# A change to a kernel

A Trainium2 kernel in raw Bass. Each change is traced through the code before it is run; then its result is given, and at the end why.

## The inputs

From the reference program:

~~~python
D_MODEL = 1024
BATCH = 1
SEQ = 256
DEPTH = 2
HEAD_DIM = 64
HG_HEADS = 4
HG_WIDTH = HG_HEADS * HEAD_DIM
HG_CHUNK = 64
ATT_HEADS = 8
ATT_KV_HEADS = 2
ATT_WIDTH = ATT_HEADS * HEAD_DIM
ATT_KV_WIDTH = ATT_KV_HEADS * HEAD_DIM
WINDOW = 128
ROPE_THETA = 10000.0
SG_GROUPS = 4
SG_WIDTH = SG_GROUPS * HEAD_DIM
SG_CHUNK = 128
MIX_WIDTH = HG_WIDTH + ATT_WIDTH + SG_WIDTH
IN_SPLITS = (HG_WIDTH, HG_WIDTH, HG_WIDTH, HG_WIDTH,
             ATT_WIDTH, ATT_KV_WIDTH, ATT_KV_WIDTH,
             SG_WIDTH, SG_WIDTH)
IN_WIDTH = sum(IN_SPLITS)
D_FF = 2816
PLE_DIM = 256
N_NORMS = 8
EPS = 1e-6
MASK_VALUE = -1e30
LB_FLOOR = 1e-30
N_META = 16
N_A_LAYERS = DEPTH // 2
N_B_LAYERS = DEPTH - N_A_LAYERS
CONV_W = 3
N_HEADS = 8
QK_NOPE_DIM = 128
QK_ROPE_DIM = 64
V_DIM = 128
Q_RANK = 384
KV_RANK = 256
Q_BLOCK = 128
N_GROUPS = 8
EXPERTS_PER_GROUP = 8
N_EXPERTS = N_GROUPS * EXPERTS_PER_GROUP
TOP_K_IN_GROUP = 2
D_EXPERT = 256
EXPERT_BLOCK = 128
NORM_EPS = 1e-6
def setup_inputs(seed=0):
    out = dict(first_inputs(seed))
    for name, value in second_inputs(seed + 1).items():
        if name != "x":
            out[name + "_2"] = value
    return out
def setup_inputs(seed=0):
    import zlib
    import numpy as np
    out = dict(_drawn_inputs(seed))
    spreads = {}
    factors = {'attn_sinks': 4.041,
     'norm_mix_g_2': 3.59,
     'norm_ffn_g_2': 3.805,
     'kv_norm_g_2': 8.0,
     'ckv_norm_g_2': 8.0,
     'cq_norm_g_2': 8.0,
     'final_norm_g_2': 2.827}
    for name, (base, spread) in spreads.items():
        noise = np.random.default_rng([zlib.crc32(name.encode()), seed]).standard_normal(out[name].shape)
        drawn = base * np.exp(spread * noise) if base else spread * noise
        out[name] = __import__('jax').numpy.asarray(drawn.astype(out[name].dtype))
    for name, factor in factors.items():
        out[name] = (out[name] * factor).astype(out[name].dtype)
    return out
~~~

## The kernel

This version passes the check below. Parts that the changes do not touch are left out, as marked.

~~~python
from contextlib import ExitStack
import numpy as np
import concourse.bass as bass
from concourse import mybir
F32 = mybir.dt.float32
I32 = mybir.dt.int32
ALU = mybir.AluOpType
ACT = mybir.ActivationFunctionType
AX = mybir.AxisListType
P = 128
D = 1024
KD = D // P
SEQ = 256
DEPTH = 2
META = 16
T2 = META + SEQ
EPS = 1e-6
SLOTS = 4
UNIT = 6144
# ... lines 20 to 23 left out
HD = 64
LN_FLOOR = float(np.log(np.float32(1e-30)))
NG = 8
NE = 64
# ... lines 28 to 33 left out
Q_RANK = 384
KV_RANK = 256
ROPE2 = 64
NH2 = 8
# ... lines 38 to 43 left out
def const_table():
    p = np.arange(P)[:, None].astype(np.float64)
    c = np.arange(P)[None, :].astype(np.float64)
    parts, at, n = [], {}, 0
# ... lines 48 to 50 left out
        at[name] = (n, a.shape[1])
# ... lines 52 to 88 left out
def expert_parts(gate, up, down):
# ... lines 90 to 92 left out
    dn = down.reshape(layers, experts, 2, P, D).transpose(0, 1, 3, 2, 4).reshape(layers, experts, 1, P, PART)
    return np.ascontiguousarray(np.concatenate([gu, dn], 2))
def w_out_rows(w):
    heads = w[:, 256:768].reshape(DEPTH, 2, 4, HD, D).transpose(0, 2, 1, 3, 4).reshape(DEPTH, 512, D)
# ... lines 97 to 111 stand in the diff
    ang = (np.arange(T2, dtype=np.float32)[None, :] * inv[np.arange(P) % 32][:, None]).astype(np.float32).astype(np.float64)
    sign = np.where(np.arange(P) % ROPE2 < 32, -1.0, 1.0)[:, None]
    return np.concatenate([np.cos(ang), np.sin(ang) * sign], 1).astype(np.float32)
def row_starts(shapes):
    at, n = {}, 0
    for name in ROWS2:
        at[name] = n
# ... lines 119 to 156 left out
        self.attT_ready = sem("attT_ready")
# ... lines 158 to 160 left out
        self.roped = sem("roped")
        self.qk_turned = sem("qk_turned")
# ... lines 163 to 187 left out
        self.conv_ready = sem("conv_ready")
        self.h2_half = sem("h2_half")
# ... lines 190 to 194 left out
        self.out_done = sem("out_done")
        self.strips_done = sem("strips_done")
        self.strips_copied = sem("strips_copied")
        self.const2_loaded = sem("const2_loaded")
        self.final_loaded = sem("final_loaded")
        self.mla_down_done = sem("mla_down_done")
# ... lines 201 to 203 left out
        self.mla_copied = sem("mla_copied")
        self.mla_products = sem("mla_products")
        self.mla_roped = sem("mla_roped")
# ... lines 207 to 213 left out
        self.mla_masked = sem("mla_masked")
# ... lines 215 to 234 left out
def build(nc, A, out):
    ctx = ExitStack()
    with ctx:
        def sb(name, shape, dt=F32):
            return ctx.enter_context(nc.sbuf_tensor(name, shape, dt))
        S = Semaphores(lambda name: ctx.enter_context(nc.semaphore(name)))
        S_mla = [ctx.enter_context(nc.semaphore(f"mla_loaded{i}")) for i in range(5)]
        unit_loaded = [ctx.enter_context(nc.semaphore(f"unit_loaded{i}")) for i in range(SLOTS)]
        unit_free = [ctx.enter_context(nc.semaphore(f"unit_free{i}")) for i in range(SLOTS)]
        ring = sb("ring", [P, SLOTS, UNIT])
        h = sb("h", [P, 3, D])
        xn = sb("xn", [P, 3, D])
        xT = sb("xT", [P, KD, T2])
# ... lines 248 to 252 left out
        arena = sb("arena", [P, ARENA])
        PS = ctx.enter_context(nc.psum_tensor("PS", [P, 8, 512], F32))
# ... lines 255 to 257 left out
        def cst(name):
            o, n = CONST_AT[name]
            return const2[:, o:o + n] if name in SECOND else const[:, o:o + n]
# ... lines 261 to 289 left out
        def take(at, shape):
            n = int(np.prod(shape))
            assert at + n <= ARENA, (at, shape)
            v = arena[:, at:at + n]
            if len(shape) == 2:
                v = v.rearrange("p (a b) -> p a b", a=shape[0])
            elif len(shape) == 3:
                v = v.rearrange("p (a b c) -> p a b c", a=shape[0], b=shape[1])
            elif len(shape) == 4:
                v = v.rearrange("p (a b c d) -> p a b c d", a=shape[0], b=shape[1], c=shape[2])
            return v
# ... lines 301 to 329 left out
        def xcol(t):
            return slice(META + P * t, META + P * (t + 1)) if t < 2 else slice(0, META)
# ... lines 332 to 382 left out
        def tile2(v):
            return v.rearrange("p (a b) -> p a b", a=2)
        def slot_w(slot, k, w):
            return ring[:, slot, 0:k * w].rearrange("p (k w) -> p k w", k=k)
# ... lines 387 to 395 left out
        def several(name, n):
            return [[ctx.enter_context(nc.semaphore(f"moe{i}_{name}{j}")) for j in range(n)] for i in range(DEPTH)]
        slot_free = several("slot_free", SLOTS)
# ... lines 399 to 404 left out
        convT = take(2180, [KD, T2])
        rb3, rb3sq = arena[:, 4400:4400 + T2], arena[:, 4672:4672 + T2]
        diag3 = take(4944, [3, P])
        strips = take(5328, [2, 512])
        conv_out_a = take(6352, [10, 512])
        conv_out_b = rowsf[:, 1024:4096].rearrange("p (k n) -> p k n", k=6)
        def conv_out(n, k):
            if n == 0:
                return conv_out_a[:, k, :]
            return conv_out_a[:, 8 + k, :] if k < 2 else conv_out_b[:, k - 2, :]
        wr = take(11704, [KD, NG + NE])
# ... lines 416 to 444 left out
        rope_rows_ = take(0, [2, T2])
        rsb, ksb, qsb = [arena[:, 544 + T2 * i:544 + T2 * (i + 1)] for i in range(3)]
        latsq = take(1360, [5, T2])
        ropetmp = take(2720, [2, 2, T2])
        ckvT = take(3808, [2, T2])
        cqT = take(4352, [3, T2])
        krT = arena[:, 5296:5296 + T2]
        qrT = take(5568, [NH2 // 2, T2])
        val = take(6656, [3, NH2 * P])
        diagm = take(9728, [3, P])
        knT, qnT = xT2, xT
        prob = [take(544 * i, [2, T2]) for i in range(4)]
# ... lines 457 to 467 stand in the diff
            return v.rearrange("p (h k) -> p h k", k=META)
        def mla_weights(sp, groups):
            def load(n, dst, src, pieces):
                w = src.shape[1] // pieces
                for i in range(pieces):
# ... lines 473 to 484 stand in the diff
                    sp.dma_start(slot_w(n, KD, 512)[:, a:a + 4], wo[:, a:a + 4, 512 * n:512 * (n + 1)]).then_inc(S_mla[4], 16)
        MLA_LOADS = [2, 2, 2, 3, 4]
        def mla_spread(pe, n):
# ... lines 488 to 500 left out
        def mla_pe(pe):
            mm = nc.tensor.matmul
            for t in range(2):
# ... lines 504 to 520 stand in the diff
                    mla_spread(pe, 1)
            pe.wait_ge(S_mla[1], 16 * MLA_LOADS[1])
            down(dq, xT, 0, 4)
# ... lines 524 to 528 left out
            item = 0
            def bank_of():
                nonlocal item
                if item >= 4:
                    pe.wait_ge(S.mla_copied, item - 3)
                item += 1
                return (item - 1) % 4
            pe.wait_ge(S.mla_latents, 2)
            pe.wait_ge(S_mla[2], 16 * MLA_LOADS[2])
# ... lines 538 to 545 left out
            for t in range(3):
                w = META if t == 2 else P
                for hf in range(2):
                    b = bank_of()
                    for k in range(2):
                        last = mm(PS[0:w, b, :], lhsT=ckvT[:, k, xcol(t)], rhs=ukv[:, k, 4 * hf:4 * hf + 4, P:2 * P],
                                  start=k == 0, stop=k == 1)
# ... lines 553 to 591 stand in the diff
                pe.wait_ge(S.xn_ready, PROBS0 + s + 1)
                if p is None:
                    for hd in range(NH2):
                        c = slice(hd * META, (hd + 1) * META)
                        last = nc.tensor.transpose(PS[0:META, b, c], prob_meta[:, c], ident[0:META, 0:META])
                else:
                    for i in range(2):
                        for c in keys(t)[1]:
                            ck = META if c == 2 else P
                            last = nc.tensor.transpose(PS[0:ck, b + i, c * P:(c + 1) * P], prob[s % 4][:, i, xcol(c)], ident)
                last.then_inc(S.mla_probs_turned, 1)
            def outputs(s):
# ... lines 604 to 609 left out
                else:
                    pieces = keys(t)[1]
                    for i in range(2):
                        hd = 2 * p + i
                        for n_, c in enumerate(pieces):
                            ck = META if c == 2 else P
# ... lines 616 to 642 stand in the diff
            for u, (t, n) in enumerate(((0, 0), (0, 1), (1, 0), (1, 1))):
                act.wait_ge(S.h2T_vec, H2T_VEC[2] + u + 1)
                h2_copied(2, u + 1, t, n, 4 + u, cols("norm_mix_g_2", 8, 8))
            for u, (t, n) in enumerate(((0, 0), (0, 1), (1, 0), (1, 1))):
                h2_square(2, u + 1, t, n)
# ... lines 648 to 663 stand in the diff
                for hf in range(2):
# ... lines 665 to 672 stand in the diff
                if p is None:
                    a_.activation(prob_meta, prob_meta, ACT.Exp).then_inc(S.mla_probs, 1)
                    return
                nk = keys(t)[0]
                for i in range(2):
                    last = a_.activation(prob[s % 4][:, i, 0:nk], prob[s % 4][:, i, 0:nk], ACT.Exp,
                                         bias=sneg[:, b + i:b + i + 1], accum_out=ssum[:, b + i:b + i + 1])
                last.then_inc(S.mla_probs, 1)
            def probs_copied(s):
                (t, p), b = STEPS[s], bank_set(s)
                act.wait_ge(S.mla_probs_turned, s + 1)
                if p is None:
                    a_.activation(probT_meta, PS[0:META, b, 0:NH2 * META], ACT.Copy).then_inc(S.mla_probsT, 1)
                    return
                nx = len(keys(t)[1]) - 1
                a_.activation(probT[s % 4][:, :, 0:nx, :], PS[:, b:b + 2, 0:nx * P].rearrange("p i (c q) -> p i c q", q=P), ACT.Copy)
                a_.activation(probT[s % 4][0:META, :, 2, :], PS[0:META, b:b + 2, 2 * P:3 * P], ACT.Copy).then_inc(S.mla_probsT, 1)
            def outputs_copied(s):
                (t, p), b = STEPS[s], bank_set(s)
                act.wait_ge(S.mla_pv, s + 1)
                if p is None:
                    a_.activation(xT[:, :, 0:META], meta_heads(PS[:, b + 1, 0:NH2 * META]), ACT.Copy).then_inc(S.attT_ready, 1)
# ... lines 695 to 706 stand in the diff
            v_, settle = nc.vector, dve.drain
            kv_gain = cols("kv_norm_g_2", 8)
            for u, (t, n) in enumerate(((0, 0), (0, 1), (1, 0), (1, 1))):
# ... lines 710 to 722 left out
            def latent_rstd(n, width, r):
# ... lines 724 to 726 left out
                dve.drain().then_inc(S.ms_ready, 1)
                dve.wait_ge(S.rstd_ready, r + 1)
            v_.tensor_scalar(eps_ms, ms[:, 0:3], EPS, None, ALU.mult)
# ... lines 730 to 738 stand in the diff
            v_.tensor_tensor(krT, krT, rsb, ALU.mult)
            latent_rstd(2, KV_RANK, 31)
            diagonal()
# ... lines 742 to 747 left out
            diagonal()
            spread(5, qsb)
            settle()
# ... lines 751 to 761 stand in the diff
            def masked(s):
                (t, p), b, c = STEPS[s], bank_set(s), 2 * (s % 4)
                dve.wait_ge(S.mla_scores, s + 1)
# ... lines 765 to 776 left out
                nk = keys(t)[0]
# ... lines 778 to 784 left out
            def scaled(s):
# ... lines 786 to 795 left out
                    return
                nk = keys(t)[0]
                pv = prob[s % 4][:, :, 0:nk]
# ... lines 799 to 810 stand in the diff
                v = ring[:, i, :].rearrange("p (s k f) -> p s k f", s=3, k=KD)
                load(16, i, [(v[:, s], bcu[:, :, s * D + 256 * i:s * D + 256 * (i + 1)]) for s in range(3)])
            w = A["conv_w_out_2"][0].rearrange("(k p) f -> p k f", p=P)
            sp.wait_ge(S.h_upd, 9)
            for a, b in ((0, 3), (3, 6), (6, 8)):
                sp.dma_start(conv_out_a[:, a:b], w[:, a:b, 0:512]).then_inc(S.final_loaded, 16)
            sp.dma_start(conv_out_a[:, 8:10], w[:, 0:2, 512:1024]).then_inc(S.final_loaded, 16)
            for a, b in ((2, 5), (5, 8)):
                sp.dma_start(conv_out_b[:, a - 2:b - 2], w[:, a:b, 512:1024]).then_inc(S.final_loaded, 16)
# ... lines 820 to 822 left out
        def experts(sp, i):
            def part(e, j, n):
                src = A["expert_parts"][i][e]
                return sp.dma_start(ring[:, j, PART * n:PART * (n + 1)], src[:, n].rearrange("o p w -> p (o w)"))
            def gate_up(e, j, half):
                part(e, j, half).then_inc(gu_loaded[i][half], 16)
            def down(e, j):
                part(e, j, 2).then_inc(M[i].dn_loaded, 16)
            for pair in ((0, 1), (2, 3)) if i == 0 else ((2, 3), (0, 1)):
                for j in pair:
                    sp.wait_ge(slot_free[i][j], 1)
# ... lines 834 to 838 left out
            sp.wait_ge(M[i].routed, 1)
# ... lines 840 to 855 left out
        H2_HALF = {1: 0, 2: 5, 3: 10, 4: 15}
# ... lines 857 to 859 left out
        def h2_copied(b, turned_at, t, n, bank, gain):
            act = nc.scalar
            act.wait_ge(S.h2_turned, H2_TURNED[b] + turned_at)
            for k in range(4):
                last = act.activation(xT[:, 4 * n + k, xcol(t)], PS[:, bank, k * P:(k + 1) * P], ACT.Copy,
                                      scale=gain[:, 4 * n + k:4 * n + k + 1])
            last.then_inc(S.h2T_act, 1)
        def h2_square(b, half_at, t, n):
            act = nc.scalar
            if half_at is not None:
                act.wait_ge(S.h2_half, H2_HALF[b] + half_at)
            pr, c = (META, slice(0, D)) if t == 2 else (P, slice(512 * n, 512 * n + 512))
            return act.activation(xn[0:pr, t, c], h[0:pr, t, c], ACT.Square, scale=1.0 / 32, accum_out=ssq[0:pr, n, t:t + 1])
        def meta_copied(dve, b, turned_at, bank, outs):
            dve.wait_ge(S.h2_turned, H2_TURNED[b] + turned_at)
            for dst, gain in outs:
                last = nc.vector.tensor_tensor(dst[:, :, 0:META], PS[:, bank, 0:KD * META].rearrange("p (k w) -> p k w", w=META),
                                               gain.unsqueeze(2).to_broadcast([P, KD, META]), ALU.mult)
            last.then_inc(S.h2T_vec, 1)
        def last_quarter(dve, b, turned_at, gain):
            dve.wait_ge(S.h2_turned, H2_TURNED[b] + turned_at)
            nc.vector.tensor_tensor(xT[:, 4:8, xcol(1)], PS[:, 3, :].rearrange("p (k w) -> p k w", w=P),
                                    gain[:, 4:8].unsqueeze(2).to_broadcast([P, 4, P]), ALU.mult).then_inc(S.h2T_vec, 1)
# ... lines 883 to 886 left out
        def h2_turn(b, t, n, bank, half_at):
            pe = nc.tensor
            if b:
                pe.wait_ge(S.h2_half, H2_HALF[b] + half_at)
            if t == 2:
                for k in range(KD):
                    last = pe.transpose(PS[:, bank, k * META:(k + 1) * META], h[0:META, 2, k * P:(k + 1) * P], ident[0:META, 0:META])
            else:
# ... lines 895 to 942 stand in the diff
            pe.wait_ge(S.h2T_vec, H2T_VEC[b] + 1)
            logits(2)
            pe.wait_ge(S.h2T_act, H2T_ACT[b] + 3)
# ... lines 946 to 949 left out
        def out_act(act, i, gain):
            b = 2 * i + 1
            act.wait_ge(S.strips_done, 4 * i + 4)
            nc.scalar.activation(strips, PS[:, 4:6, :], ACT.Copy).then_inc(S.strips_copied, 1)
# ... lines 954 to 977 stand in the diff
            act.dma_start(const2, A["const_table2"]).then_inc(S.const2_loaded, 16)
            router_loads(act, 0)
            gain = cols("norm_mix_g_2", 8)
# ... lines 981 to 990 left out
            for t in range(2):
                act.wait_ge(S.h2_half, H2_HALF[4] + t + 1)
                a_.activation(xn[:, t, :], h[:, t, :], ACT.Square, scale=1.0 / 32, accum_out=ssq[:, 0, t:t + 1]).then_inc(S.h2_sq, 1)
        def router_loads(act, i):
            with nc.allow_non_contiguous_dma(reason="short rows"):
                act.dma_start(wr[:, :, 0:NG], A["w_grp_2"][i].rearrange("(k p) f -> p k f", p=P)).then_inc(M[i].router_loaded, 16)
                act.dma_start(gk, A["norm_ffn_g_2"][i].rearrange("(p k) -> p k", k=KD)).then_inc(M[i].router_loaded, 16)
            act.dma_start(wr[:, :, NG:], A["w_exp_2"][i].rearrange("(k p) f -> p k f", p=P)).then_inc(M[i].router_loaded, 16)
        def moe_act(act, i, r):
# ... lines 1000 to 1002 left out
            act.drain()
# ... lines 1004 to 1026 left out
        def second_vec(dve, rstd):
            v_, settle = nc.vector, dve.drain
            v_.memset(zp[:, :, 0:2], 0.0)
            gain = cols("norm_mix_g_2", 8)
# ... lines 1031 to 1067 left out
        def moe_vec(dve, i, r):
# ... lines 1069 to 1107 left out
            tmp = e1.rearrange("p t (e g) -> p t e g", e=8)
# ... lines 1109 to 1244 left out
            for t, banks in ((0, 6), (1, 0), (2, 2))[0:3 - i]:
# ... lines 1246 to 1250 left out
                else:
                    w = META if t == 2 else P
                    v_.tensor_tensor(tile2(h[0:w, t, :]), tile2(h[0:w, t, :]), PS[0:w, banks:banks + 2, :],
                                     ALU.add).then_inc(S.h2_half, 1)
        def second_pe(pe, loaded, dense):
# ... lines 1256 to 1262 left out
            for x in range(KD):
                slot, j, b = x // 2, x % 2, x % 2
# ... lines 1265 to 1267 left out
                if x >= 2:
                    pe.wait_ge(S.conv_ready, x - 1)
# ... lines 1270 to 1277 left out
                            spread_ = mm(PS[:, 7, xcol(t)], lhsT=cst("ones")[0:r, :], rhs=diag3[0:r, t, 0:r], start=True, stop=True)
                        spread_.then_inc(S.r_done, 1)
                last.then_inc(S.conv_products, 1)
                if j == 1:
# ... lines 1282 to 1291 stand in the diff
            for k in range(kk):
                last = nc.tensor.matmul(PS[0:rows_, bank, at:at + width], lhsT=src[:, k, xcol(t)], rhs=w[:, k, 0:width],
                                        start=k == 0, stop=k == kk - 1)
# ... lines 1295 to 1381 left out
        def _(sp):
# ... lines 1383 to 1385 left out
            def load(use, slot, parts):
                assert len(parts) == 3
                sp.wait_ge(unit_free[slot], use + 1)
                for dst, src in parts:
                    sp.dma_start(dst, src).then_inc(unit_loaded[slot], 16)
# ... lines 1391 to 1393 left out
            def kparts(slot, w, c0, n, splits=(0, 3, 6, 8)):
                dst = slot_w(slot, KD, n)
                src = w.rearrange("o (k p) f -> p (o k) f", p=P)
# ... lines 1397 to 1404 left out
            def ffn(l, u0, gu, down):
                gu, down = A[gu][bass.ds(l, 1)], A[down][bass.ds(l, 1)]
# ... lines 1407 to 1483 left out
        def _(act):
# ... lines 1485 to 1517 left out
            def mixer(l):
# ... lines 1519 to 1533 left out
                def exps(i):
                    act.wait_ge(S.scores_ready, 3 * l + i + 1)
                    h0, st = (0, (sneg, ssink, ssum, sden)) if i < 2 else (4, None)
                    if i:
                        st = (stats1[1], stats1[2], stats1[3], stats1[4])
                    neg, sink, total, den = st
                    n = 8 if i == 0 else 4
                    for hd in range(n):
                        c = slice(h0 + hd, h0 + hd + 1)
                        a_.activation(probs[i][:, hd, :], probs[i][:, hd, :], ACT.Exp, bias=neg[:, c], accum_out=total[:, c])
                    a_.activation(den[:, h0:h0 + n], sink[:, h0:h0 + n], ACT.Exp).then_inc(S.probs_ready, 1)
                def probs_copied(i):
                    act.wait_ge(S.probs_turned, 3 * l + i + 1)
                    b = (0, 5, 0)[i]
                    a_.activation(pT_[i].rearrange("p j q -> p (j q)") if i == 0 else pT_[i].rearrange("p j c q -> p (j c q)"),
                                  PS[:, b:b + 2, :].rearrange("p a b -> p (a b)"), ACT.Copy).then_inc(S.probsT_ready, 1)
# ... lines 1550 to 1633 left out
            for name in ROWS2:
# ... lines 1635 to 1637 left out
                src = ap.rearrange(f"{dims} (k c) -> ({dims} k) c", c=P) if dims else ap.rearrange("(k c) -> k c", c=P)
# ... lines 1639 to 1659 left out
        def _(dve):
# ... lines 1661 to 1669 left out
            def post(l, i, n0, factor, src, made=None):
# ... lines 1671 to 1673 left out
                def half(v, u):
# ... lines 1675 to 1736 left out
            def mixer(l):
# ... lines 1738 to 1829 left out
                def scaled(i):
                    n, h0, w = ((8, 0, P), (4, 0, 2 * P), (4, 4, 2 * P))[i]
                    total, den, inv = (ssum, sden, srden) if i == 0 else stats1[3:6]
                    hs = slice(h0, h0 + n)
                    dve.wait_ge(S.probs_ready, 3 * l + i + 1)
                    v_.tensor_tensor(inv[:, hs], total[:, hs], den[:, hs], ALU.add)
                    settle()
                    v_.reciprocal(inv[:, hs], inv[:, hs])
                    settle()
                    v_.tensor_tensor(probs[i], probs[i], inv[:, hs].unsqueeze(2).to_broadcast([P, n, w]),
                                     ALU.mult).then_inc(S.probs_scaled, 1)
# ... lines 1841 to 1905 left out
            def ple(l):
                dve.wait_ge(S.proj_done, l + 1)
                def half(u):
# ... lines 1909 to 1948 left out
        def _(pe):
# ... lines 1950 to 1968 left out
            def ffn(l, m, u0, n, with_p=False):
                def gate_up(f, local):
                    unit = u0 + local // 2
                    slot = unit % SLOTS
# ... lines 1973 to 1983 left out
                def down_part(local, t, n, first=False, final=False):
                    slot, j = (u0 + local // 2) % SLOTS, local % 2
# ... lines 1986 to 1989 left out
                def down(f, local, first=False):
# ... lines 1991 to 2027 left out
            def mixer(l):
# ... lines 2029 to 2089 left out
                def scores(i):
# ... lines 2091 to 2094 left out
                    nk = P if i == 0 else 2 * P
                    qs = slice(0, P) if i == 0 else slice(P, 2 * P)
                    for n in range(8 if i == 0 else 4):
                        g, j = (n % 2, n // 2) if i == 0 else (i - 1, n)
                        r = slice(64 * g, 64 * g + 64)
                        at = 4 * g + j if i == 0 else j
# ... lines 2101 to 2103 left out
                def probs_turn(i):
                    pe.wait_ge(S.probs_scaled, 3 * l + i + 1)
                    b = (0, 5, 0)[i]
                    p = probs[i].rearrange("p h k -> p (h k)")
                    for n in range(8):
                        last = nc.tensor.transpose(PS[:, b + n // 4, (n % 4) * P:(n % 4 + 1) * P], p[:, n * P:(n + 1) * P], ident)
                    last.then_inc(S.probs_turned, 1)
# ... lines 2111 to 2279 left out
~~~

## The check

Each version is built for the chip and then run in the instruction-level simulator with its race detector on. The run must end, and the outputs must be finite and agree with the reference within bounds. A version can fail by a data race, a semaphore race, a deadlock, NaN or inf, wrong values, a read of memory that it has not written, or a refusal by the build. The simulator fills memory that was never written with NaN and refuses most reads of bytes that still belong to an earlier tile.

## Change 1, to the kernel above

~~~diff
--- before.py
+++ after.py
@@ -97,15 +97,11 @@
     return np.ascontiguousarray(np.concatenate([w[:, 0:256], heads, w[:, 768:1024]], 1))
 def by_partition(w, k):
     return np.ascontiguousarray(w.reshape(k, P, -1).transpose(1, 0, 2).reshape(P, -1))
-def swapped(w):
-    half = w.shape[-1] // 2
-    return np.concatenate([w[..., half:], w[..., :half]], -1)
 def mla_parts(dkv, dq, ukv, uq):
     rope = dkv[:, KV_RANK:]
-    down = np.concatenate([dkv[:, :KV_RANK], rope, rope, swapped(rope), swapped(rope)], 1)
+    down = np.concatenate([dkv[:, :KV_RANK], rope, rope], 1)
     heads = uq.reshape(Q_RANK, NH2, P + ROPE2)
-    ropes = heads[:, :, P:]
-    up = np.concatenate([x.reshape(Q_RANK, -1) for x in (heads[:, :, :P], ropes, swapped(ropes))], 1)
+    up = np.concatenate([x.reshape(Q_RANK, -1) for x in (heads[:, :, :P], heads[:, :, P:])], 1)
     return by_partition(down, KD), by_partition(dq, KD), by_partition(ukv, 2), by_partition(up, 3)
 def rope_rows():
     inv = np.float32(10000.0) ** (-np.arange(0, ROPE2, 2, dtype=np.float32) / np.float32(ROPE2))
@@ -457,11 +453,12 @@
         probT = [take(2176 + 768 * i, [2, 3, P]) for i in range(4)]
         eps_ms = small[:, 192:195]
         mtop, msum = stats1[0], stats1[1]
-        STEPS = [(2, None)] + [(t, p) for t in range(2) for p in range(4)]
+        STEPS = [(t, p) for t in range(2) for p in range(4)]
+        STEPS.insert(7, (2, None))
         NS = len(STEPS)
         PROBS0, OUT0, PAIR0 = 2 * DEPTH, 2 * DEPTH, 3 * DEPTH
         def bank_set(s):
-            return 2 * ((s + 3) % 4)
+            return 2 * (s % 2 if s < 4 else (s - 2) % 3)
         def keys(t):
             return {0: (META + P, [0, 2]), 1: (T2, [0, 1, 2])}[t]
         def meta_heads(v):
@@ -473,12 +470,12 @@
                     sp.dma_start(dst[:, w * i:w * (i + 1)], src[:, w * i:w * (i + 1)]).then_inc(S_mla[n], 16)
             for half in range(2):
                 sp.wait_ge(gu_used[0][half], groups * GROUP)
-            load(0, ring[:, 0, 0:4096], A["mla_dkv"], 2)
+            load(0, ring[:, 0, 0:3072], A["mla_dkv"], 2)
             load(1, ring[:, 1, 0:3072], A["mla_dq"], 2)
             load(2, ring[:, 2, 0:4096], A["mla_ukv"], 2)
             sp.wait_ge(M[0].dn_used, groups * 2 * GROUP)
-            load(3, ring[:, 3, :], A["mla_uq"], 3)
-            sp.wait_ge(S.mla_down_done, 7)
+            load(3, ring[:, 3, 0:4608], A["mla_uq"], 3)
+            sp.wait_ge(S.mla_down_done, 6)
             wo = A["w_o_2"][0].rearrange("(k p) f -> p k f", p=P)
             for n in range(2):
                 for a in (0, 4):
@@ -504,17 +501,17 @@
                 for n in range(2):
                     h2_turn(2, t, n, 4 + 2 * t + n, 2 * t + n + 1)
             h2_turn(2, 2, 0, 3, 5)
-            dkv = ring[:, 0, 0:4096].rearrange("p (k f) -> p k f", k=KD)
+            dkv = ring[:, 0, 0:3072].rearrange("p (k f) -> p k f", k=KD)
             dq = ring[:, 1, 0:3072].rearrange("p (k f) -> p k f", k=KD)
             ukv = ring[:, 2, 0:4096].rearrange("p (k h f) -> p k h f", k=2, h=NH2)
-            uq = ring[:, 3, :].rearrange("p (k f) -> p k f", k=3)
+            uq = ring[:, 3, 0:4608].rearrange("p (k f) -> p k f", k=3)
             def down(w, src, m, bank):
                 for k in range(KD):
                     last = mm(PS[:, bank, 0:T2], lhsT=w[:, k, m * P:(m + 1) * P], rhs=src[:, k, :], start=k == 0, stop=k == KD - 1)
                 last.then_inc(S.mla_down_done, 1)
             pe.wait_ge(S_mla[0], 16 * MLA_LOADS[0])
             pe.wait_ge(S.h2T_vec, H2T_VEC[2] + 5)
-            for m in range(4):
+            for m in range(3):
                 down(dkv, xT2, m, m)
                 if m == 1:
                     pe.wait_ge(S.h2T_act, H2T_ACT[2] + 4)
@@ -553,39 +550,48 @@
                     last.then_inc(S.mla_products, 1)
             pe.wait_ge(S.mla_latents, 3)
             pe.wait_ge(S_mla[3], 16 * MLA_LOADS[3])
-            for pair in range(NH2 // 2):
+            pe.drain().then_inc(slot_free[1][2], 1)
+            def q_rope(pair):
                 if pair >= 2:
                     pe.wait_ge(S.mla_roped, pair - 1)
-                for turn in range(2):
-                    c0 = D + 512 * turn + pair * P
-                    for k in range(3):
-                        last = mm(PS[:, 4 + 2 * (pair % 2) + turn, 0:T2], lhsT=uq[:, k, c0:c0 + P], rhs=cqT[:, k, :],
-                                  start=k == 0, stop=k == 2)
+                for k in range(3):
+                    last = mm(PS[:, 6 + pair % 2, 0:T2], lhsT=uq[:, k, D + pair * P:D + (pair + 1) * P], rhs=cqT[:, k, :],
+                              start=k == 0, stop=k == 2)
                 last.then_inc(S.qk_turned, 1)
-            for hd in range(NH2):
-                b = bank_of()
+            def q_head(hd):
+                if hd >= 2:
+                    pe.wait_ge(S.mla_copied, KV_ITEMS + hd - 1)
                 for k in range(3):
-                    last = mm(PS[:, b, 0:T2], lhsT=uq[:, k, hd * P:(hd + 1) * P], rhs=cqT[:, k, :], start=k == 0, stop=k == 2)
+                    last = mm(PS[:, 4 + hd % 2, 0:T2], lhsT=uq[:, k, hd * P:(hd + 1) * P], rhs=cqT[:, k, :], start=k == 0, stop=k == 2)
                 last.then_inc(S.mla_products, 1)
-            assert item == MLA_ITEMS
-            for slot in (2, 3):
-                pe.drain().then_inc(slot_free[1][slot], 1)
-            pe.wait_ge(S.mla_copied, MLA_ITEMS)
-            pe.wait_ge(S.mla_roped, NH2 // 2)
+            def queries(pair):
+                q_rope(pair)
+                q_head(2 * pair)
+                q_head(2 * pair + 1)
             def scores(s):
                 (t, p), b = STEPS[s], bank_set(s)
-                if s >= 4:
-                    pe.wait_ge(S.attT_ready, OUT0 + s - 3)
-                for i in range(NH2 if p is None else 2):
-                    hd = i if p is None else 2 * p + i
-                    r = slice(64 * (hd % 2), 64 * (hd % 2) + 64)
-                    if p is None:
-                        nk, o = META, PS[0:META, b + hd % 2, hd // 2 * META:(hd // 2 + 1) * META]
-                    else:
-                        nk = keys(t)[0]
-                        o = PS[:, b + i, 0:nk]
-                    mm(o, lhsT=qnT[:, hd, xcol(t)], rhs=knT[:, hd, 0:nk], start=True, stop=False)
-                    last = mm(o, lhsT=qrT[r, hd // 2, xcol(t)], rhs=krT[r, 0:nk], start=False, stop=True)
+                if s < 4:
+                    pe.wait_ge(S.mla_copied, KV_ITEMS + 2 * s + 2)
+                    pe.wait_ge(S.mla_roped, s + 1)
+                if s in (2, 3):
+                    pe.wait_ge(S.attT_ready, OUT0 + s - 1)
+                elif s == 4:
+                    pe.wait_ge(S.mla_copied, MLA_ITEMS)
+                elif s > 4:
+                    pe.wait_ge(S.attT_ready, OUT0 + s - 2)
+                if p is None:
+                    for hd in range(NH2):
+                        r = slice(64 * (hd % 2), 64 * (hd % 2) + 64)
+                        o = PS[0:META, b + hd % 2, hd // 2 * META:(hd // 2 + 1) * META]
+                        mm(o, lhsT=qnT[:, hd, xcol(t)], rhs=knT[:, hd, 0:META], start=True, stop=False)
+                        last = mm(o, lhsT=qrT[r, hd // 2, xcol(t)], rhs=krT[r, 0:META], start=False, stop=True)
+                else:
+                    nk = keys(t)[0]
+                    for i in range(2):
+                        mm(PS[:, b + i, 0:nk], lhsT=qnT[:, 2 * p + i, xcol(t)], rhs=knT[:, 2 * p + i, 0:nk], start=True, stop=False)
+                    for i in range(2):
+                        r = slice(64 * i, 64 * i + 64)
+                        last = mm(PS[:, b + i, 0:nk], lhsT=qrT[r, p, xcol(t)], rhs=krT[r, 0:nk], start=False, stop=True)
                 last.then_inc(S.mla_scores, 1)
             def probs_turn(s):
                 (t, p), b = STEPS[s], bank_set(s)
@@ -616,27 +622,63 @@
                             last = mm(PS[:, b, i * P:(i + 1) * P], lhsT=val[0:ck, c, hd * P:(hd + 1) * P],
                                       rhs=probT[s % 4][0:ck, i, c, :], start=n_ == 0, stop=n_ == len(pieces) - 1)
                 last.then_inc(S.mla_pv, 1)
-            def projected(n):
-                pe.wait_ge(S_mla[4], 16 * MLA_LOADS[4])
-                pe.wait_ge(S.attT_ready, OUT0 + 6)
-                for k in range(KD):
-                    last = mm(PS[:, n, :], lhsT=xT[:, k, xcol(0)], rhs=slot_w(n, KD, 512)[:, k, :], start=k == 0, stop=k == KD - 1)
-                last.then_inc(S.out_done, 1)
-            for s in range(3):
-                scores(s)
-            for s in range(NS):
-                if s:
-                    outputs(s - 1)
+            def projected(t, n, pair):
+                pe.wait_ge(S.attT_ready, OUT0 + STEPS.index((t, pair)) + 1)
+                if pair == 0:
+                    if t == 0:
+                        pe.wait_ge(S_mla[4], 16 * MLA_LOADS[4])
+                        pe.wait_ge(S.mla_roped, NH2 // 2)
+                    else:
+                        pe.wait_ge(S.h2_half, H2_HALF[3] + n + 1)
+                for k in (2 * pair, 2 * pair + 1):
+                    last = mm(PS[:, 6 + n, :], lhsT=xT[:, k, xcol(t)], rhs=slot_w(n, KD, 512)[:, k, :], start=k == 0, stop=k == KD - 1)
+                if pair == 3:
+                    last.then_inc(S.out_done, 1)
+            queries(0)
+            queries(1)
+            scores(0)
+            queries(2)
+            scores(1)
+            probs_turn(0)
+            q_rope(3)
+            q_head(6)
+            outputs(0)
+            q_head(7)
+            pe.drain().then_inc(slot_free[1][3], 1)
+            probs_turn(1)
+            scores(2)
+            for s in range(2, 6):
+                projected(0, 0, s - 2)
+                outputs(s - 1)
+                projected(0, 1, s - 2)
+                scores(s + 1)
                 probs_turn(s)
-                if s + 3 < NS:
-                    scores(s + 3)
-                if s >= 6 and s < 8:
-                    projected(s - 6)
-            outputs(NS - 1)
-            pe.wait_ge(S.attT_ready, OUT0 + NS)
-        MLA_ITEMS = 2 * NH2 + 6
-        prob_meta = prob[0][0:META, :, :].rearrange("p a b -> p (a b)")[:, 0:NH2 * META]
-        probT_meta = probT[0][0:META, 0, 0, :]
+            for s in (6, 7):
+                projected(1, 0, s - 6)
+                outputs(s - 1)
+                projected(1, 1, s - 6)
+                scores(s + 1)
+                probs_turn(s)
+            for n in range(2):
+                projected(1, n, 2)
+            outputs(7)
+            for n in range(2):
+                h2_turn(3, 0, n, 2 + n, n + 1)
+            probs_turn(8)
+            pe.wait_ge(S.attT_ready, OUT0 + 8)
+            meta_strips(xT, lambda n, k: slot_w(n, KD, 512)[:, k, :])
+            outputs(8)
+            projected(1, 0, 3)
+            pe.drain().then_inc(slot_free[1][0], 1)
+            meta_fold(1, 0)
+            projected(1, 1, 3)
+            pe.drain().then_inc(slot_free[1][1], 1)
+            h2_turn(3, 2, 0, 6, 4)
+            h2_turn(3, 1, 0, 0, 3)
+        KV_ITEMS = NH2 + 6
+        MLA_ITEMS = KV_ITEMS + NH2
+        prob_meta = prob[3][0:META, :, :].rearrange("p a b -> p (a b)")[:, 0:NH2 * META]
+        probT_meta = probT[3][0:META, 0, 0, :]
         def mla_act(act):
             a_ = nc.scalar
             act.dma_start(rope_rows_, A["mla_rope"].rearrange("p (a b) -> p a b", a=2)).then_inc(S.const2_loaded, 16)
@@ -648,16 +690,19 @@
             h2_square(2, 5, 2, 0).then_inc(S.h2_sq, 1)
             for m in range(5):
                 bank = m if m < 2 else 2 + m
-                act.wait_ge(S.mla_down_done, bank + 1)
+                act.wait_ge(S.mla_down_done, m + 1 if m < 2 else m + 2)
                 a_.activation(latsq[:, m, :], PS[:, bank, 0:T2], ACT.Square).then_inc(S.mla_lat_copied, 1)
                 if m == 1:
                     router_loads(act, 1)
             item = 0
             def copy(dst, w, cols_):
                 nonlocal item
+                bank = item % 4 if item < KV_ITEMS else 4 + (item - KV_ITEMS) % 2
                 act.wait_ge(S.mla_products, item + 1)
-                a_.activation(dst, PS[0:w, item % 4, 0:cols_], ACT.Copy).then_inc(S.mla_copied, 1)
+                a_.activation(dst, PS[0:w, bank, 0:cols_], ACT.Copy).then_inc(S.mla_copied, 1)
                 item += 1
+            def q_copied(hd):
+                copy(qnT[:, hd, :], P, T2)
             for hd in range(NH2):
                 copy(knT[:, hd, :], P, T2)
             for t in range(3):
@@ -665,8 +710,6 @@
                     w = META if t == 2 else P
                     copy(val[0:w, t, hf * 512:(hf + 1) * 512], w, 512)
             act.preload_act_table_set("exp_and_others")
-            for hd in range(NH2):
-                copy(qnT[:, hd, :], P, T2)
             def exps(s):
                 (t, p), b = STEPS[s], 2 * (s % 4)
                 act.wait_ge(S.mla_masked, s + 1)
@@ -695,12 +738,23 @@
                 else:
                     a_.activation(xT[:, 2 * p:2 * p + 2, xcol(t)], PS[:, b, 0:2 * P].rearrange("p (i q) -> p i q", q=P),
                                   ACT.Copy).then_inc(S.attT_ready, 1)
+            for hd in range(4):
+                q_copied(hd)
             exps(0)
+            q_copied(4)
+            q_copied(5)
             exps(1)
-            for s in range(NS):
+            probs_copied(0)
+            q_copied(6)
+            outputs_copied(0)
+            q_copied(7)
+            probs_copied(1)
+            exps(2)
+            outputs_copied(1)
+            for s in range(2, NS):
                 probs_copied(s)
-                if s + 2 < NS:
-                    exps(s + 2)
+                if s + 1 < NS:
+                    exps(s + 1)
                 outputs_copied(s)
             act.dma_start(rows[:, 3, :], A["final_norm_g_2"].unsqueeze(0).to_broadcast([P, D])).then_inc(S.final_loaded, 16)
         def mla_vec(dve):
@@ -730,9 +784,13 @@
             diagonal()
             spread(1, rsb).then_inc(S.mla_latents, 1)
             dve.wait_ge(S.const2_loaded, 48)
-            dve.wait_ge(S.mla_down_done, 4)
-            for i in range(2):
-                v_.tensor_tensor(ropetmp[:, 0, i, :], PS[:, 2 + i, 0:T2], rope_rows_[:, i, :], ALU.mult)
+            dve.wait_ge(S.mla_down_done, 3)
+            def turned_by(tmp, bank):
+                v_.tensor_tensor(tmp[:, 0, :], PS[:, bank, 0:T2], rope_rows_[:, 0, :], ALU.mult)
+                for j in range(4):
+                    a, b = 32 * j, 32 * (j ^ 1)
+                    v_.tensor_tensor(tmp[a:a + 32, 1, :], PS[b:b + 32, bank, 0:T2], rope_rows_[a:a + 32, 1, :], ALU.mult)
+            turned_by(ropetmp[:, 0], 2)
             settle()
             v_.tensor_tensor(krT, ropetmp[:, 0, 0, :], ropetmp[:, 0, 1, :], ALU.add)
             settle()
@@ -751,11 +809,10 @@
             for k in range(3):
                 last = v_.scalar_tensor_tensor(cqT[:, k, :], PS[:, 4 + k, 0:T2], cols("cq_norm_g_2", 1, k), qsb, ALU.mult, ALU.mult)
             last.then_inc(S.mla_latents, 1)
-            for pair in range(NH2 // 2):
+            def roped(pair):
                 dve.wait_ge(S.qk_turned, PAIR0 + pair + 1)
                 tmp = ropetmp[:, pair % 2]
-                for i in range(2):
-                    v_.tensor_tensor(tmp[:, i, :], PS[:, 4 + 2 * (pair % 2) + i, 0:T2], rope_rows_[:, i, :], ALU.mult)
+                turned_by(tmp, 6 + pair % 2)
                 settle()
                 v_.tensor_tensor(qrT[:, pair, :], tmp[:, 0, :], tmp[:, 1, :], ALU.add).then_inc(S.mla_roped, 1)
             scale = (P + ROPE2) ** -0.5
@@ -799,12 +856,23 @@
                 v_.reciprocal(srden[:, c:c + 2], ssum[:, c:c + 2])
                 settle()
                 v_.tensor_tensor(pv, pv, srden[:, c:c + 2].unsqueeze(2).to_broadcast([P, 2, nk]), ALU.mult).then_inc(S.xn_ready, 1)
+            roped(0)
+            roped(1)
             masked(0)
+            roped(2)
             masked(1)
-            for s in range(NS):
+            scaled(0)
+            roped(3)
+            scaled(1)
+            masked(2)
+            for s in range(2, NS):
                 scaled(s)
-                if s + 2 < NS:
-                    masked(s + 2)
+                if s == 5:
+                    out_added(dve, 1, 1, 0, 0)
+                if s + 1 < NS:
+                    masked(s + 1)
+                if s == 5:
+                    out_added(dve, 1, 2, 0, 1)
         def second_weights(sp, load):
             bcu = A["conv_w_in_2"][0].rearrange("(k p) f -> p k f", p=P)
             for i in range(4):
@@ -895,48 +963,49 @@
                 for k in range(4):
                     last = pe.transpose(PS[:, bank, k * P:(k + 1) * P], h[:, t, (4 * n + k) * P:(4 * n + k + 1) * P], ident)
             last.then_inc(S.h2_turned, 1)
-        def out_projection(pe, i, src, w, slots):
+        def meta_strips(src, w):
+            for n in range(2):
+                for c in range(2):
+                    for j in range(4):
+                        last = nc.tensor.matmul(PS[32 * j:32 * j + 32, 4 + n, :], lhsT=src[:, 2 * j + c, 0:32], rhs=w(n, 2 * j + c),
+                                                start=c == 0, stop=c == 1)
+                        if n == c == 1:
+                            last.then_inc(S.strips_done, 1)
+        def meta_fold(i, bank):
+            pe = nc.tensor
+            pe.wait_ge(S.const2_loaded, 32)
+            pe.wait_ge(S.strips_copied, i + 1)
+            for n in range(2):
+                last = pe.matmul(PS[0:META, bank + n, :], lhsT=cst("fold"), rhs=strips[:, n, :], start=True, stop=True)
+            last.then_inc(S.out_done, 1)
+        def conv_projection(pe):
             mm = nc.tensor.matmul
-            b = 2 * i + 1
             def products(t, n, ks):
                 for k in ks:
-                    last = mm(PS[:, 2 * t + n, :], lhsT=src[:, k, xcol(t)], rhs=w(n, k), start=k == 0, stop=k == KD - 1)
+                    last = mm(PS[:, 2 * t + n, :], lhsT=convT[:, k, xcol(t)], rhs=conv_out(n, k), start=k == 0, stop=k == KD - 1)
                 return last
+            for n in range(2):
+                products(0, n, range(KD - 1))
+            pe.wait_ge(S.conv_ready, KD)
+            for n in range(2):
+                products(0, n, [KD - 1]).then_inc(S.out_done, 1)
+            meta_strips(convT, conv_out)
+            products(1, 0, range(KD)).then_inc(S.out_done, 1)
+            meta_fold(0, 6)
+            for n in range(2):
+                h2_turn(1, 0, n, n, n + 1)
+            products(1, 1, range(4))
+            h2_turn(1, 2, 0, 6, 4)
+            h2_turn(1, 1, 0, 2, 3)
+            products(1, 1, range(4, KD)).then_inc(S.out_done, 1)
+        def router_products(pe, i):
+            b = 2 * i + 1
             def logits(t, ks=range(KD)):
                 r = META if t == 2 else P
                 for k in ks:
-                    last = mm(PS[0:r, 4, t * (NG + NE):(t + 1) * (NG + NE)], lhsT=xT[:, k, xcol(t)], rhs=wr[:, k, :],
-                              start=k == 0, stop=k == KD - 1)
+                    last = nc.tensor.matmul(PS[0:r, 4, t * (NG + NE):(t + 1) * (NG + NE)], lhsT=xT[:, k, xcol(t)], rhs=wr[:, k, :],
+                                            start=k == 0, stop=k == KD - 1)
                 return last
-            if i == 0:
-                for n in range(2):
-                    products(0, n, range(KD - 1))
-                pe.wait_ge(S.conv_ready, KD)
-                for n in range(2):
-                    products(0, n, [KD - 1]).then_inc(S.out_done, 1)
-            for n in range(2):
-                for c in range(2):
-                    for j in range(4):
-                        last = mm(PS[32 * j:32 * j + 32, 4 + n, :], lhsT=src[:, 2 * j + c, 0:32], rhs=w(n, 2 * j + c),
-                                  start=c == 0, stop=c == 1)
-                        if n == c == 1:
-                            last.then_inc(S.strips_done, 1)
-            products(1, 0, range(KD)).then_inc(S.out_done, 1)
-            if slots:
-                pe.drain().then_inc(slot_free[i][slots[0]], 1)
-            pe.wait_ge(S.const2_loaded, 32)
-            pe.wait_ge(S.strips_copied, i + 1)
-            for n in range(2):
-                last = mm(PS[0:META, 6 + n, :], lhsT=cst("fold"), rhs=strips[:, n, :], start=True, stop=True)
-            last.then_inc(S.out_done, 1)
-            for n in range(2):
-                h2_turn(b, 0, n, n, n + 1)
-            products(1, 1, range(4))
-            h2_turn(b, 2, 0, 6, 4)
-            h2_turn(b, 1, 0, 2, 3)
-            products(1, 1, range(4, KD)).then_inc(S.out_done, 1)
-            if slots:
-                pe.drain().then_inc(slot_free[i][slots[1]], 1)
             pe.wait_ge(M[i].router_loaded, 48)
             pe.wait_ge(S.h2T_act, H2T_ACT[b] + 2)
             logits(0)
@@ -954,24 +1023,28 @@
             for n in range(2):
                 h2_square(b, n + 1, 0, n)
             for n in range(2):
-                h2_copied(b, n + 1, 0, n, n, gain)
+                h2_copied(b, n + 1, 0, n, 2 * i + n, gain)
             h2_square(b, 3, 1, 0)
             h2_square(b, 4, 2, 0)
-            h2_copied(b, 4, 1, 0, 2, gain)
+            h2_copied(b, 4, 1, 0, 2 - 2 * i, gain)
             h2_square(b, 5, 1, 1).then_inc(S.h2_sq, 1)
+        OUT_BANK = [{(0, 0): 0, (0, 1): 1, (1, 0): 2, (1, 1): 3}, {(0, 0): 6, (0, 1): 7, (1, 0): 6, (1, 1): 7}]
+        FOLD_BANK = [6, 0]
+        def out_added(dve, i, count, t, n):
+            dve.wait_ge(S.out_done, 5 * i + count)
+            c = slice(512 * n, 512 * n + 512)
+            nc.vector.tensor_tensor(h[:, t, c], h[:, t, c], PS[:, OUT_BANK[i][t, n], :], ALU.add).then_inc(S.h2_half, 1)
         def out_vec(dve, i, gain):
-            v_ = nc.vector
-            b = 2 * i + 1
-            for u, (t, n) in enumerate(((0, 0), (0, 1), (1, 0))):
-                dve.wait_ge(S.out_done, 5 * i + u + 1)
-                c = slice(512 * n, 512 * n + 512)
-                v_.tensor_tensor(h[:, t, c], h[:, t, c], PS[:, 2 * t + n, :], ALU.add).then_inc(S.h2_half, 1)
+            if i == 0:
+                out_added(dve, i, 1, 0, 0)
+                out_added(dve, i, 2, 0, 1)
+            out_added(dve, i, 3, 1, 0)
             dve.wait_ge(S.out_done, 5 * i + 4)
-            v_.tensor_tensor(tile2(h[0:META, 2, :]), tile2(h[0:META, 2, :]), PS[0:META, 6:8, :], ALU.add).then_inc(S.h2_half, 1)
-            meta_copied(dve, b, 3, 6, [(xT, gain)])
-            dve.wait_ge(S.out_done, 5 * i + 5)
-            v_.tensor_tensor(h[:, 1, 512:D], h[:, 1, 512:D], PS[:, 3, :], ALU.add).then_inc(S.h2_half, 1)
-            last_quarter(dve, b, 5, gain)
+            f = FOLD_BANK[i]
+            nc.vector.tensor_tensor(tile2(h[0:META, 2, :]), tile2(h[0:META, 2, :]), PS[0:META, f:f + 2, :], ALU.add).then_inc(S.h2_half, 1)
+            meta_copied(dve, 2 * i + 1, 3, 6, [(xT, gain)])
+            out_added(dve, i, 5, 1, 1)
+            last_quarter(dve, 2 * i + 1, 5, gain)
         def second_act(act):
             a_ = nc.scalar
             act.wait_ge(S.h_upd, 9)
@@ -1282,10 +1355,11 @@
                     pe.drain().then_inc(slot_free[0][slot], 1)
             pe.wait_ge(S.final_loaded, 112)
             pe.wait_ge(S.conv_ready, KD - 1)
-            out_projection(pe, 0, convT, conv_out, ())
+            conv_projection(pe)
+            router_products(pe, 0)
             moe_pe(pe, 0)
             mla_pe(pe)
-            out_projection(pe, 1, xT, lambda n, k: slot_w(n, KD, 512)[:, k, :], (0, 1))
+            router_products(pe, 1)
             moe_pe(pe, 1)
         def dense_rows(src, w, bank, t, width, kk, at=0):
             rows_ = META if t == 2 else P
~~~

### Trace

**Step 1. Hunks in order.**
- Host weights: `mla_parts` drops the swapped rope copies. The down width becomes 384 and the up width 1536.
- `STEPS` puts the meta step at index 7, and `bank_set` is new.
- Loads: slot 0 takes 3072 columns, slot 3 takes 4608, and `mla_down_done` is awaited at 6.
- `mla_pe`: three kv down products. `q_rope` uses banks 6 and 7, `q_head` banks 4 and 5. `scores`, `projected` and the whole PE order are new. `prob_meta` and `probT_meta` move to index 3.
- `mla_act`: new wait counts, copy banks and order.
- `mla_vec`: `turned_by` reads PSUM by quadrants. `roped` is interleaved with `masked` and `scaled`, and `out_added` moves into the loop.
- `out_projection` is split into `meta_strips`, `meta_fold`, `conv_projection` and `router_products`. `out_act` and `out_vec` get new banks.

**Step 2. Shapes and down counts.** Dkv is 256+64+64 = 384 columns, times KD 8 = 3072. Up is 1024+512 = 1536, times 3 = 4608. `q_rope` reads column `D + pair * P`, at most 1024+512, inside the width. Down products increment to 1, 2, 3 for dkv and 4, 5, 6 for dq. ACT waits for 1, 2 and then `m + 2` = 4, 5, 6, on banks 0, 1, 4, 5, 6. DVE waits for 3 before bank 2. These agree.

**Step 3. Is `turned_by` legal and right?** Out and the SBUF input start at partition `a`; the PSUM input starts at `b = 32 * (j ^ 1)`. There is one PSUM tensor input and one SBUF input, so the two-SBUF-inputs hang on the Trainium skill's VectorE page does not apply, and the limit of one PSUM tensor input is kept. Value: out rows 0..31 take the product's rows 32..63 times the signed sine of rows 0..31, which is the old swapped product.

**Step 4. PSUM banks of the steps.** `bank_set` gives s=0..8: 0, 2, 0, 2, 4, 0, 2, 4, 0. `scores(2)` waits `attT_ready` OUT0+1, after output 0 left bank 0. `scores(3)` waits OUT0+2. `scores(4)` waits for all 22 copies, so banks 4 and 5 are empty. `scores(5)` waits OUT0+3 for s=2; s=6 waits for s=3, s=7 for s=4, s=8 for s=5. `q_head(2)` waits `mla_copied` 15, which is head 0 leaving bank 4. `q_rope(2)` waits `mla_roped` 1. `projected(0, 0, 0)` takes bank 6 after `mla_roped` 4. No bank is reused early.

**Step 5. Deadlock on the opening?** PE: queries 0 and 1, `scores(0)`, queries 2, `scores(1)`, `probs_turn(0)`. ACT: four copies, `exps(0)`, copies 4 and 5, `exps(1)`, `probs_copied(0)`. DVE: `roped(0)`, `roped(1)`, `masked(0)`, `roped(2)`, `masked(1)`, `scaled(0)`, `roped(3)`. `q_head(5)` needs copy 18, which is head 3. `scores(1)` needs copy 18 and `mla_roped` 2. `probs_turn(0)` needs `scaled(0)`, which needs `exps(0)`. `roped(3)` needs `q_rope(3)`, issued after `probs_turn(0)`. Every wait has an earlier producer.

**Step 6. Does the interleaving respect the arena overlays?** Previously all four `roped` trips ended before `masked(0)`. Now score processing starts between them, so every address counts:
- `rope_rows_ = take(0, [2, T2])`: columns 0..543.
- `prob = [take(544 * i, [2, T2]) ...]`: `prob[0]` is also columns 0..543.
- `ropetmp = take(2720, ...)`: 2720..3807. `probT[0]` is 2176..2943, `probT[1]` 2944..3711.
- `cqT`: 4352..5167, over `probT[2]` and `probT[3]`.

For `probT[0]`: `probs_copied(0)` follows `probs_turn(0)`, which follows `scaled(0)`, and that follows `roped(2)` on DVE. For `probT[1]`: `scaled(1)` follows `roped(3)`. `cqT` is last read by `q_head(7)`, and `probT[2]` is filled after `probs_turn(2)`, later on PE. Those three hold.

`prob[0]` against `rope_rows_` does not. `turned_by` still reads `rope_rows_[:, 0, :]` and `rope_rows_[a:a + 32, 1, :]` for pairs 2 and 3, while step 0 owns `prob[0]`.

**Step 7. Following that overlay.** For s=0, t=0 and `keys(0)` gives nk = 144. `exps(0)` on ACT waits only `S.mla_masked` 1, then runs `a_.activation(prob[s % 4][:, i, 0:nk], ..., ACT.Exp, ...)` in place: arena columns 0..143 and 272..415 are read and written. DVE, once `masked(0)` has issued, goes to `roped(2)`. Its printed wait is `dve.wait_ge(S.qk_turned, PAIR0 + pair + 1)`, an increment by PE's `q_rope(2)`, and then it reads `rope_rows_` columns 0..543.

Could some wait order the two? `q_rope(2)` waits `mla_roped` 1, which says nothing of ACT. `exps(0)` precedes `q_copied(4)` on ACT, but `q_rope(2)` does not wait for that copy. The first DVE wait on `mla_probs` belongs to `scaled(0)`, two calls after `roped(2)`. In the other direction `exps(0)` waits for `masked(0)`, which precedes `roped(2)`, so it does not wait for the read. ACT's write and DVE's read of the same SBUF bytes are unordered.

The body of `masked` is left out, but the in-place Exp needs the scores in `prob[0]`, and the printed activation alone makes the race. Independently, `masked(0)` must already have replaced the cosine and sine entries there, so pairs 2 and 3 would rotate by scores. `roped(3)` then reads probabilities left by `scaled(0)`.

**Step 8. Remaining middle and tail.** `projected(0, n, 3)` raises `out_done` to 6 and 7, matching `out_added(dve, 1, 1, ...)` and `(…, 2, …)`. `projected(1, n, 0)` waits `h2_half` 11 and 12, so banks 6 and 7 have been read. `meta_strips` reads `xT` columns 0..31, and 16..31 belong to block 0, which `h2_copied` overwrites after the early `h2_turn(3, 0, ...)`. Yet `out_act` begins with `act.wait_ge(S.strips_done, 4 * i + 4)`, which is 8, so ACT comes after the strips. `meta_fold(1, 0)` uses banks 0 and 1 after OUT0+9. `h2_turn(3, 2, 0, 6, 4)` waits `h2_half` 14, after bank 6 and the fold were read. The turn of block 1's second half lies in lines left out.

**Step 9. Forecast.** Counts, banks and queue order hold in the printed lines. The fault is the rotation table sharing arena columns 0..543 with `prob[0]`: `exps(0)` on ACT against `roped(2)` on DVE, unordered on every schedule. Wrong values would follow from the same overlay, but the race detector should meet the unordered pair during the run, before outputs are compared. A data race is expected.

Verdict before the run: it fails with a data race (chance of passing: 4 in 100).

### Result

The version failed with a data race.

~~~text
RaceCondition: Single-core race (core 0)
READ(arena) without proper synchronization with prior op WRITE(arena) which is Activation instruction #551, but this READ is only synchronized with Activation instructions through #548.
Prior Instruction I-1856 : ACT Activation wait:S[mla_masked]>=1 out=[dt.float32@arena_set:[[12288, 128], [1, 144]], dt.float32@small_set+80:[[256, 128], [1, 1]]] in=[dt.float32@arena_set:[[12288, 128], [1, 144]], dt.float32@small_set+64:[[256, 128], [1, 1]], 1, 0] func=ActivationFunctionType.Exp 
Current Instruction I-3419 : DVE TensorTensor wait:S[qk_turned]>=9 out=[dt.float32@arena_set+2720:[[12288, 128], [1, 272]]] in=[dt.float32@PS_set+3072:[[4096, 128], [1, 272]], dt.float32@arena_set:[[12288, 128], [1, 272]]] op=AluOpType.mult 
~~~

## Trying a fix

Step 7 found it: I-1856 is `exps(0)` writing arena columns 0..143; I-3419, waiting `qk_turned` 9, is `roped(2)` reading `rope_rows_`. The table must outlive `roped(3)`; rotating `prob` gives its columns to `prob[3]`, first filled by `masked(3)`, in already-overlaid space.

~~~diff
--- before.py
+++ after.py
@@ -450,5 +450,5 @@
         diagm = take(9728, [3, P])
         knT, qnT = xT2, xT
-        prob = [take(544 * i, [2, T2]) for i in range(4)]
+        prob = [take(544 * ((i + 1) % 4), [2, T2]) for i in range(4)]
         probT = [take(2176 + 768 * i, [2, 3, P]) for i in range(4)]
         eps_ms = small[:, 192:195]
~~~

`prob[0]` and `prob[1]` now start at columns 544 and 1088, over `rsb`, `ksb`, `qsb` and part of `latsq`, whose printed uses end before `masked(0)`. `prob[3]` covers the table only after `roped(3)` on DVE, and `prob_meta` follows it. The four slots still end at 2175, and every reuse distance stays four steps. The remaining risk is a second fault in the new tail, where the turn of block 1's last quarter is not printed. Chance of passing: 85 in 100.

The patched version passed the check.

The pass confirms that the unordered pair is gone and that no second fault showed. The patched version was not run on a chip. The patch cures the fault by moving storage: it adds no wait and gives up neither the interleaving nor any overlap that the change made. That `masked(3)` is the first to fill `prob[3]` rests on its left-out body. The readers of `ksb` and `latsq` also stand in left-out lines, so that these buffers are done with before the moved slots are filled rests on those lines and on the passing run. No other printed place needs mending.

## Why change 1 failed

Two buffers may share bytes when the last use of one is ordered before the first write of the other; that follows from the engines being independent. Before the change, program order on DVE put all `roped` trips ahead of `masked(0)`, and `exps` waited for `mla_masked`. The hazard would stand on a chip too (not run): the architecture page of the Trainium skill calls unsynced access by two engines a real hazard.

The trace in hindsight. Steps 6 and 7 decided it: the shared columns, then the absence of any wait that orders the write on ACT and the read on DVE. Recounted, these hold: `bank_set` 0, 2, 0, 2, 4, 0, 2, 4, 0; 14 and 22 copies; `out_done` 6 and 7; `strips_done` 8. The place of the first `mla_probs` wait in `scaled(0)`, in steps 5 and 7, and the overwriting by `masked(0)` rest on left-out lines. Step 7 says that pairs 2 and 3 would rotate by scores; by its own next sentence pair 3 meets probabilities, and pair 2 may meet scores or their exponentials, since `exps(0)` is not ordered against `roped(2)`. Neither can occur in the patched version, since neither `prob[0]` nor `prob[1]` covers the table.

To carry over. When a change interleaves two phases that once ran one after the other, list every overlaid buffer of both phases by address and find, for each overlap, the wait, or on one engine the program order with a wait or a drain in between, that puts the earlier phase's last use, read or write, before the later phase's first write.
